# A change to a kernel

A Trainium2 kernel in Tile. Each change is traced through the code before it is run; then its result is given, and at the end why.

## The inputs

From the reference program:

~~~python
D_MODEL = 1024
BATCH = 1
SEQ = 2048
DEPTH = 2
GRID_W = 64
CTX_LEN = 256
D_CHUNK = D_MODEL // 4
D_ATTN = D_MODEL // 2
D_LRU = D_MODEL // 4
D_MIX = D_CHUNK + D_ATTN + D_LRU
CHUNK = 128
A_GROUPS = 4
A_GDIM = D_CHUNK // A_GROUPS
HEAD_DIM = 64
N_HEADS = D_ATTN // HEAD_DIM
N_KV_HEADS = N_HEADS // 4
GQA_GROUP = N_HEADS // N_KV_HEADS
D_KV = N_KV_HEADS * HEAD_DIM
Q_BLOCK = 128
ROPE_THETA = 10000.0
LRU_BLOCKS = 4
LRU_BDIM = D_LRU // LRU_BLOCKS
CONV_W = 4
LRU_C = 8.0
N_DIR = 2
IN_SPLITS = (D_CHUNK, D_CHUNK, D_CHUNK,
             D_ATTN, D_KV, D_KV, D_ATTN,
             D_LRU, D_LRU)
IN_OFFSETS = tuple(int(s) for s in np.cumsum(IN_SPLITS)[:-1])
D_IN = int(sum(IN_SPLITS))
ALPHA = (2.0 * DEPTH) ** 0.25
BETA = (8.0 * DEPTH) ** -0.25
LN_EPS = 1e-6
RMS_EPS = 1e-6
kernel_name = "hybrid_parallel_groups_dit_block"
_first_inputs = setup_inputs
_narrow_inputs = setup_inputs
~~~

The reference program's inputs, by name, type and shape:

~~~text
x: float32 [1, 2048, 1024]
c: float32 [1, 1024]
ctx: float32 [1, 256, 1024]
c_ctx: float32 [1024]
w_ada: float32 [2, 1024, 3072]
b_ada: float32 [2, 3072]
w_in: float32 [2, 1024, 2560]
a_norm_g: float32 [2, 256]
a_norm_b: float32 [2, 256]
a_ws: float32 [2, 4, 128, 128]
a_bs: float32 [2, 4, 128]
q_norm_g: float32 [2, 64]
k_norm_g: float32 [2, 64]
conv_w: float32 [2, 4, 256]
conv_b: float32 [2, 256]
lru_wr: float32 [2, 2, 4, 64, 64]
lru_br: float32 [2, 2, 256]
lru_wi: float32 [2, 2, 4, 64, 64]
lru_bi: float32 [2, 2, 256]
lru_lam: float32 [2, 2, 256]
w_o: float32 [2, 1024, 1024]
ln_g: float32 [2, 1024]
ln_b: float32 [2, 1024]
~~~

## The kernel

This version passes the check below. Parts that the changes do not touch are left out, as marked.

~~~python
import math
from contextlib import ExitStack
import concourse.bass as bass
import concourse.tile as tile
from concourse import mybir
from concourse._compat import with_exitstack
F32 = mybir.dt.float32
F16 = mybir.dt.float16
BF16 = mybir.dt.bfloat16
I32 = mybir.dt.int32
AF = mybir.ActivationFunctionType
OP = mybir.AluOpType
AX = mybir.AxisListType.X
PSUM = bass.MemoryType.PSUM
DRAM = bass.MemoryType.DRAM
D = 1024
KC = 8
SEQ = 2048
CTX = 256
TB = 256
NB = 1 + SEQ // TB
NKT = (CTX + SEQ) // 128
D_IN = 2560
ALPHA = (2.0 * 2) ** 0.25
LN_EPS = 1e-6
RMS_EPS = 1e-6
WS = 256.0
# ... lines 28 to 35 left out
):
    nc = tc.nc
    DEPTH = w_in.shape[0]
    V, S, G, T = nc.vector, nc.scalar, nc.gpsimd, nc.tensor
    cst = ctx.enter_context(tc.tile_pool(name="cst", bufs=1))
    dr = ctx.enter_context(tc.tile_pool(name="dr", bufs=1, space=DRAM))
    idF = cst.tile([128, 128], F32, name="idF")
    with tc.tile_pool(name="io", bufs=1) as p:
        iot = p.tile([128, 128], I32, name="iot")
        G.iota(iot, pattern=[[1, 128]], base=0, channel_multiplier=-1)
        V.tensor_scalar(idF, iot, 0.0, None, op0=OP.is_equal)
    idH = cst.tile([128, 128], F16, name="idH")
# ... lines 48 to 57 left out
    VX = cst.tile([128, NKT, 2, 130], F16, name="VX")
# ... lines 59 to 63 left out
    def rsq(pool, dst, src, scale, eps, n):
        t = pool.tile([128, n], F32, name="rsq_t", tag=f"rsq{n}", bufs=2)
        G.tensor_scalar(t, src, scale, eps, op0=OP.mult, op1=OP.add)
        G.tensor_tensor(dst, t, nhalf[:, :n], op=OP.pow)
    with tc.tile_pool(name="c0", bufs=1) as p, tc.tile_pool(name="c0p", bufs=1, space=PSUM) as pp:
# ... lines 69 to 71 left out
        S.activation(craw, craw, AF.Silu)
        cps = pp.tile([128, 2, KC], F32, name="cps")
        T.transpose(cps.rearrange("p i k -> p (i k)"), craw, idF[:16, :16])
        V.tensor_copy(vcs, cps.rearrange("p i k -> p k i"))
    def ada(l, js):
        with tc.tile_pool(name=f"ada{l}_{js[0]}", bufs=1, reuse_waits="tile") as p, \
                tc.tile_pool(name=f"adap{l}_{js[0]}", bufs=1, space=PSUM, reuse_waits="tile") as pp:
            for j in js:
                acc = pp.tile([2, 2, 512], F32, name="acc", tag="acc", bufs=2)
                for k in range(KC):
# ... lines 82 to 84 left out
                    for n in range(2):
                        T.matmul(acc[:, n], vcs[:, k], w[:, n], start=(k == 0), stop=(k == KC - 1))
                bt = p.tile([2, D], F32, name="bt", tag="bt", bufs=2)
                nc.scalar.dma_start(bt, rows_bcast(b_ada[l, j * D:(j + 1) * D], D, 2))
                row = p.tile([2, D], F32, name="row", tag="row", bufs=2)
                V.scalar_tensor_tensor(row, acc.rearrange("p a b -> p (a b)"), 1.0 if j == 1 else 0.0,
                                       bt, op0=OP.add, op1=OP.add)
                if j == 2:
                    nc.sync.dma_start(gate_d[l], row)
                else:
                    tp = pp.tile([128, KC, 2], F32, name="tp", tag="tp", bufs=2)
                    for k in range(KC):
                        T.transpose(tp[:, k], row[:, k * 128:(k + 1) * 128], idF[:2, :2])
                    V.tensor_copy(adaT[l][j], tp)
    GRP = {"uv": (0, 512), "ag": (512, 512), "kv": (1024, 512), "bg": (1536, 512), "cc": (2048, 512)}
    def load_w(l, g, pool, stage):
        c0, w = GRP[g]
        wh = pool.tile([128, KC, w], F16, name=f"wh_{g}")
        wl = pool.tile([128, KC, w], F16, name=f"wl_{g}")
        Wt[l][g] = (wh, wl)
        for k in range(KC):
            wf = stage()
            nc.sync.dma_start(wf, w_in[l, k * 128:(k + 1) * 128, c0:c0 + w])
            if k % 2:
                S.activation(wh[:, k], wf, AF.Copy, scale=WS)
            else:
                G.tensor_scalar(wh[:, k], wf, WS, 1.0, op0=OP.mult, op1=OP.mult)
            V.scalar_tensor_tensor(wl[:, k], wf, WS, wh[:, k], op0=OP.mult, op1=OP.subtract)
            yield
    Wt = [{} for _ in range(DEPTH)]
    def pump(gens, n):
        while n and gens:
            try:
                next(gens[0])
                n -= 1
            except StopIteration:
                gens.pop(0)
    def layer(l):
        last = l == DEPTH - 1
        x_src = x[0] if l == 0 else x1_d
        c_src = ctxt[0] if l == 0 else c1_d
        x_dst = out[0] if last else x1_d
        QSd = [dr.tile([128, 8, TB], F16, name=f"QSd{l}_{b}") for b in range(NB)]
        SBd = [dr.tile([128, 2, 512], F32, name=f"SBd{l}_{b}") for b in range(NB)]
        YAd = [dr.tile([128, 2, 2, TB], F16, name=f"YAd{l}_{b}") for b in range(NB)]
        LRd = [dr.tile([4, 128, 2, TB], F32, name=f"LRd{l}_{b}") for b in range(NB)]
        full = lambda b: b > 0 or not last
# ... lines 132 to 138 stand in the diff
            zp = st.enter_context(tc.tile_pool(name=f"zp{l}", bufs=1, reuse_waits="tile"))
            pp = st.enter_context(tc.tile_pool(name=f"zps{l}", bufs=1, space=PSUM, reuse_waits="tile"))
            prow = wp.tile([22, 128], F32, name="prow")
            nc.scalar.dma_start(prow[0:4], lru_lam[l].rearrange("d (a p) -> (d a) p", p=128))
            nc.scalar.dma_start(prow[4:8], lru_br[l].rearrange("d (a p) -> (d a) p", p=128))
            nc.scalar.dma_start(prow[8:12], lru_bi[l].rearrange("d (a p) -> (d a) p", p=128))
            nc.scalar.dma_start(prow[12:20], conv_w[l].rearrange("d (a p) -> (d a) p", p=128))
            nc.scalar.dma_start(prow[20:22], conv_b[l].rearrange("(a p) -> a p", p=128))
            tps = pp.tile([128, 512], F32, name="tps", tag="tr", bufs=2)
            T.transpose(tps[:, 0:22], prow, idF[:22, :22])
# ... lines 149 to 152 left out
            t1 = wp.tile([128, 4], F32, name="t1")
            t2 = wp.tile([128, 4], F32, name="t2")
            t3 = wp.tile([128, 4], F32, name="t3")
            S.activation(t0, pc[:, 0:4], AF.Abs)
            S.activation(t0, t0, AF.Exp, scale=-1.0)
            V.tensor_scalar(t1, t0, 2.0, None, op0=OP.add)
            V.reciprocal(t1, t1)
            V.tensor_tensor(t1, t1, t0, op=OP.mult)
            V.tensor_tensor(t2, t1, t1, op=OP.mult)
            V.memset(t3, 1.0 / 17)
            for i in range(7, -1, -1):
                V.tensor_tensor(t3, t3, t2, op=OP.mult)
                V.tensor_scalar(t3, t3, 1.0 / (2 * i + 1), None, op0=OP.add)
            V.tensor_tensor(t3, t3, t1, op=OP.mult)
            V.tensor_scalar(t3, t3, 2.0, None, op0=OP.mult)
            V.tensor_scalar(t0, pc[:, 0:4], -1.0, 0.0, op0=OP.mult, op1=OP.max)
            V.tensor_tensor(t3, t3, t0, op=OP.add)
# ... lines 170 to 172 left out
            for gi, src in enumerate((lru_wr, lru_wi)):
                for d in range(2):
                    for hb in range(2):
                        nc.scalar.dma_start(
                            lwf[hb * 64:(hb + 1) * 64, d, gi, :, hb * 64:(hb + 1) * 64],
                            src[l, d].rearrange("(a h) i j -> h i a j", h=2)[hb])
            lwh = wp.tile([128, 2, 2, 2, 128], F16, name="lwh")
            V.tensor_copy(lwh, lwf)
            lwl = wp.tile([128, 2, 2, 2, 128], F16, name="lwl")
            V.tensor_tensor(lwl, lwf, lwh, op=OP.subtract)
            wsf = zp.tile([128, 4, 128], F32, name="wsf", tag="xm", bufs=2)
            nc.scalar.dma_start(wsf, a_ws[l].rearrange("g p q -> p g q"))
            wsp = pp.tile([128, 512], F32, name="wsp", tag="tr", bufs=2)
            for g in range(4):
                T.transpose(wsp[:, g * 128:(g + 1) * 128], wsf[:, g], idF)
            wsh = wp.tile([128, 4, 128], F16, name="wsh")
            V.tensor_copy(wsh.rearrange("p g q -> p (g q)"), wsp)
            wsl = wp.tile([128, 4, 128], F16, name="wsl")
            V.tensor_tensor(wsl.rearrange("p g q -> p (g q)"), wsp, wsh.rearrange("p g q -> p (g q)"),
                            op=OP.subtract)
            bsr = wp.tile([4, 128], F32, name="bsr")
            nc.scalar.dma_start(bsr, a_bs[l])
            bsp = pp.tile([128, 512], F32, name="bsp", tag="tr", bufs=2)
            T.transpose(bsp[:, 0:4], bsr, idF[:4, :4])
            bs = wp.tile([128, 4], F32, name="bs")
            V.tensor_copy(bs, bsp[:, 0:4])
            ang = wp.tile([128, 256], F32, name="ang")
            nc.scalar.dma_start(ang, rows_bcast(a_norm_g[l], 256))
            anb = wp.tile([128, 256], F32, name="anb")
            nc.scalar.dma_start(anb, rows_bcast(a_norm_b[l], 256))
            gqk = wp.tile([128, 2, 64], F32, name="gqk")
            nc.scalar.dma_start(gqk[:, 0], rows_bcast(q_norm_g[l], 64))
            nc.scalar.dma_start(gqk[:, 1], rows_bcast(k_norm_g[l], 64))
            V.tensor_scalar(gqk[:, 0], gqk[:, 0], 0.125, None, op0=OP.mult)
            gsw = wp.tile([128, 2, 2, 2, 16], F32, name="gsw")
            gq5 = gqk.rearrange("p a (h s f) -> p a h s f", h=2, s=2)
# ... lines 209 to 238 stand in the diff
            def lru(b):
                n = TB
                rx = rxb[b]
                xr = zp.tile([128, 2, n], F32, name="xr", tag="xr")
                for cc in range(2):
                    V.tensor_scalar(xr[:, cc], rx[:, cc, 0:n], pc[:, 12 + cc:13 + cc], pc[:, 20 + cc:21 + cc],
                                    op0=OP.mult, op1=OP.add)
                    for j in range(1, 4):
                        i = 12 + 2 * j + cc
                        V.scalar_tensor_tensor(xr[:, cc], rx[:, cc, j:j + n], pc[:, i:i + 1], xr[:, cc],
                                               op0=OP.mult, op1=OP.add)
                xrh = zp.tile([128, 2, n], F16, name="xrh", tag="xrh")
# ... lines 251 to 256 stand in the diff
                        ps = pp.tile([128, 2, n], F32, name="gps", tag="zc", bufs=2)
                        g = zp.tile([128, 2, n], F32, name=f"gt{gi}", tag=f"gt{gi}", bufs=1 + gi)
                        for cc in range(2):
                            hh, ll = lwh[:, d, gi, cc], lwl[:, d, gi, cc]
# ... lines 261 to 269 stand in the diff
                                        op0=OP.mult, op1=OP.mult)
                    th = zp.tile([128, 2, n], F32, name="th", tag="th")
                    S.activation(th, r, AF.Tanh)
                    a = zp.tile([128, 2, n], F32, name="lra", tag="lra", bufs=2)
                    S.activation(a, r, AF.Exp, scale=-1.0)
                    S.activation(r, a, AF.Square)
                    V.scalar_tensor_tensor(th, r, 1.0, th, op0=OP.add, op1=OP.mult)
                    S.activation(th, th, AF.Sqrt)
                    G.tensor_tensor(ig, ig, xr, op=OP.mult)
                    bx = ig
                    V.tensor_tensor(bx, th, ig, op=OP.mult)
                    if d == 0:
                        h = zp.tile([128, 2, n], F32, name="hf", tag="hf")
                        hc = zp.tile([128, 2], F32, name="hc", tag="hc", bufs=2)
                        for cc in range(2):
                            V.tensor_tensor_scan(h[:, cc], a[:, cc], bx[:, cc],
                                                 0.0 if b == 0 else hfl[cc], op0=OP.mult, op1=OP.add)
                            hfl[cc] = hc[:, cc:cc + 1]
                        V.tensor_copy(hc, h[:, :, n - 1])
                        if full(b):
# ... lines 290 to 448 stand in the diff
                rt = zp.tile([128, 2, 10], F32, name="rt", tag="rt")
                G.tensor_scalar(rt[:, :, h0:], ss[:, :, h0:], 1.0 / 64, RMS_EPS * WS * WS, op0=OP.mult, op1=OP.add)
                G.tensor_tensor(rs[:, :, h0:], rt[:, :, h0:],
# ... lines 452 to 460 stand in the diff
                    if b == 0:
                        if full(b):
# ... lines 463 to 474 stand in the diff
                        for (a0, a1, i) in ((0, 8, 0), (8, 10, 1)):
# ... lines 476 to 511 stand in the diff
            for b in order:
                bs_ = slice(b * TB, (b + 1) * TB)
# ... lines 514 to 521 stand in the diff
                        V.tensor_tensor_scan(hb[:, ::-1], lr[:, 2, ::-1], lr[:, 3, ::-1], hbl[cc],
                                             op0=OP.mult, op1=OP.add)
                        hbl[cc] = hb[:, 0:1]
                    G.tensor_tensor(lr[:, 0], lr[:, 0], hb, op=OP.add)
                    G.tensor_tensor(lr[:, 0], lr[:, 0], lr[:, 1], op=OP.mult)
                    S.activation(YC[:, 0, cc, bs_], lr[:, 0], AF.Copy, scale=ysc(b))
                    V.scalar_tensor_tensor(YC[:, 1, cc, bs_], lr[:, 0], ysc(b), YC[:, 0, cc, bs_],
                                           op0=OP.mult, op1=OP.subtract)
                    yield
        def att_phase():
            st = ExitStack()
            p = st.enter_context(tc.tile_pool(name=f"ap{l}", bufs=1, reuse_waits="tile"))
            wp = st.enter_context(tc.tile_pool(name=f"aw{l}", bufs=1, reuse_waits="tile"))
            YC = wp.tile([128, 2, 2, CTX + SEQ], F16, name="YC")
            pp = st.enter_context(tc.tile_pool(name=f"aps{l}", bufs=1, space=PSUM, reuse_waits="tile"))
            OH = wp.tile([128, KC, D], F16, name="OH")
            OL = wp.tile([128, KC, D], F16, name="OL")
            def wo_prep():
                for k in range(KC):
                    wf = p.tile([128, D], F32, name="wof", tag="xw", bufs=2)
                    nc.sync.dma_start(wf, w_o[l, k * 128:(k + 1) * 128])
                    yield
                    S.activation(OH[:, k], wf, AF.Copy, scale=WS)
                    V.scalar_tensor_tensor(OL[:, k], wf, WS, OH[:, k], op0=OP.mult, op1=OP.subtract)
                    yield
            gB = wp.tile([128, 2, D], F32, name="gB")
            for i in range(2 if full(0) else 1):
# ... lines 549 to 554 left out
            units = [(b, h) for b in range(1, NB) for h in range(8)]
            if full(0):
# ... lines 557 to 561 left out
            def load(b):
                QS = p.tile([128, 8, TB], F16, name="aQS", tag="aQS", bufs=2)
                nc.sync.dma_start(QS, QSd[b])
                QB = p.tile([65, 8, TB], F16, name="aQB", tag="aQB", bufs=2)
                nc.sync.dma_start(QB[0:64], QSd[b][0:64])
                blk[b] = (QS, QB)
            def load_sb(b):
                sb = p.tile([128, 2, 512], F32, name="asb", tag="asb", bufs=2)
                nc.sync.dma_start(sb, SBd[b])
                sbs[b] = sb
            def load_ya(b):
                ya = p.tile([128, 2, 2, TB], F16, name="aya", tag="aya", bufs=2)
                nc.sync.dma_start(ya, YAd[b])
                yas[b] = ya
            def maxp(u):
# ... lines 577 to 579 left out
                QS, QB = blk[b]
                kv = h // 4
# ... lines 582 to 602 left out
            def ada_dve(l2):
                one = p.tile([128, 1], F32, name="one", tag="one")
                V.memset(one, 1.0)
                for j in (1, 0, 2):
                    nci = 1 if (j == 2 and l2 == DEPTH - 1) else 2
                    gt = p.tile([128, 2, KC], F32, name="agt", tag="agt")
                    for h in range(2):
                        c0 = j * D + h * 512
# ... lines 611 to 645 left out
                    gs = p.tile([16, 128], F32, name="ags", tag="ags")
# ... lines 647 to 651 left out
            def scores(u, j):
                b, h = units[u]
                QS, QB = blk[b]
                kv = h // 4
# ... lines 656 to 660 left out
                for i in range(2):
                    kt = 2 * j + i
# ... lines 663 to 670 left out
            def attend(u, j):
                b, h = units[u]
                kv = h // 4
                npr = NKT // 2 if b else 1
                if j == 0:
                    pvs[u] = pp.tile([128, 2, 130], F32, name="pv", tag="pv", bufs=2)
                pv = pvs[u]
                Ph, Pl = pls.pop((u, j))
                for i in range(2):
                    kt = 2 * j + i
                    for t in range(2):
                        ts = slice(t * 128, (t + 1) * 128)
# ... lines 683 to 706 left out
            def wo(b):
# ... lines 708 to 710 left out
                ya = yas.pop(b)
                ci = 0 if b else 1
                src = x_src[(b - 1) * TB:b * TB] if b else c_src
                dst = x_dst[(b - 1) * TB:b * TB] if b else c1_d
                yt = p.tile([128, 2, 4, TB], F16, name="yt", tag="yt", bufs=1)
                for c2 in range(2):
# ... lines 717 to 721 left out
                    cs = slice(2 * c2, 2 * c2 + 2)
# ... lines 723 to 732 left out
                for t in range(2):
                    ts = slice(t * 128, (t + 1) * 128)
# ... lines 735 to 752 left out
                    mv = p.tile([128, 2], F32, name="amv", tag="amv", bufs=2)
                    V.bn_aggr(mv, st6)
                    rv = p.tile([128, 1], F32, name="arv", tag="arv", bufs=2)
# ... lines 756 to 758 left out
                    S.activation(r, r, AF.Identity, bias=nm, scale=rv)
                    G.tensor_tensor(r, r, lng, op=OP.mult)
                    G.tensor_tensor(r, r, lnb, op=OP.add)
                    nc.scalar.dma_start(dst[ts], r)
                    yield
# ... lines 764 to 766 left out
            steps = [(u, j) for u, (b, h) in enumerate(units) for j in range(NKT // 2 if b else 1)]
            mx = [maxp(u) for u in range(len(units))]
            def upto(u):
                while len(units) - len(mx) <= u and mx:
                    try:
                        next(mx[0])
                    except StopIteration:
                        mx.pop(0)
            fill = []
            rights = ExitStack()
            lrp = rights.enter_context(tc.tile_pool(name=f"lr{l}", bufs=1, side="right", reuse_waits="tile"))
            def fill_main():
                back, prep = lru_back(lrp, YC), wo_prep()
                for a in back:
                    yield
                    if next(prep, None) is None:
                        yield
                rights.close()
                for a in prep:
                    yield
                if not last:
                    wpool = wst.enter_context(tc.tile_pool(name=f"wpre{l}", bufs=1, side="right",
                                                           reuse_waits="tile"))
                    for a in ada_dve(l + 1):
                        yield
                    for g in PRE:
                        for a in load_w(l + 1, g, wpool, lambda: p.tile([128, 512], F32, name="wfp",
                                                                        tag="xw", bufs=2)):
                            yield
                            yield
            fill = [fill_main()]
            with tc.manual_schedule(engines={nc.tensor.engine}):
                upto(1)
                due = 0.0
                for s in range(len(steps) + LAG):
                    if s < len(steps):
# ... lines 803 to 806 left out
                        if len(units) - len(mx) < u + LOOK:
# ... lines 808 to 810 left out
                            pump(mx, n)
                    if s >= LAG:
                        attend(*steps[s - LAG])
                    pump(wos, 1)
                    if s % 3 or s < 60:
                        pump(fill, 1)
                pump(fill, 1000)
                pump(wos, 1000)
            st.close()
# ... lines 820 to 826 stand in the diff
        with ExitStack() as lctx:
            layer(l)
_INS = ['x', 'c', 'ctx', 'c_ctx', 'w_ada', 'b_ada', 'w_in', 'a_norm_g', 'a_norm_b', 'a_ws', 'a_bs',
        'q_norm_g', 'k_norm_g', 'conv_w', 'conv_b', 'lru_wr', 'lru_br', 'lru_wi', 'lru_bi', 'lru_lam',
        'w_o', 'ln_g', 'ln_b']
_OUTS = [((1, 2048, 1024), 'float32')]
def rope_table(n=SEQ, grid_w=64, theta=10000.0, nf=16):
# ... lines 834 to 837 left out
    for half, idx in enumerate((pos // grid_w, pos % grid_w)):
        ang = idx.astype(np.float32)[:, None] * inv
        co, si = np.cos(ang), np.sin(ang)
# ... lines 841 to 843 left out
def kernel(**inputs):
# ... lines 845 to 851 left out
    for name in _INS + ["rope"]:
        a = rope_table() if name == "rope" else _np.ascontiguousarray(inputs[name])
        arrays[f"in_{name}_dram"] = a
        args.append(nc.dram_tensor(f"in_{name}_dram", a.shape, _mybir.dt.from_np(a.dtype), kind="ExternalInput").ap())
    for i, (shape, dtype) in enumerate(_OUTS):
        dt = _mybir.dt.from_np(_np.dtype(dtype))
        args.append(nc.dram_tensor(f"out_{i}_dram", shape, dt, kind="ExternalOutput").ap())
# ... lines 859 to 862 left out
~~~

## The check

Each version is built for the chip and then run in the instruction-level simulator with its race detector on. The run must end, and the outputs must be finite and agree with the reference within bounds. A version can fail by a data race, a semaphore race, a deadlock, NaN or inf, wrong values, a read of memory that it has not written, or a refusal by the build. The simulator fills memory that was never written with NaN and refuses most reads of bytes that still belong to an earlier tile. Tile gives a tile its slot at its first write; tiles of one tag take their slots in the order in which the code first writes them, while other ready work may be reordered; a deadlock over slots is found when the kernel is built. The race detector takes semaphore waits and drains, with what follows from them, as order. Queue order serves between TensorE's matmuls and transposes, except in the row-tile case below; on another engine it does not order a compute instruction's write after an earlier compute instruction's read, whatever the distance. It also counts as data races, when nothing orders them, two engines on one PSUM bank and 32-partition quadrant, reads included; two matmuls from different row tiles of one tiling mode into one bank and quadrant; and two Pool instructions in which different Q7 cores both read or both write the same 16 partitions, the cores being counted from each operand's start partition. A wait on an engine's compute instruction covers its earlier compute instructions. Most reads of SBUF or PSUM bytes last written under another tensor's name are refused, padding included.

## Change 1, to the kernel above

~~~diff
--- before.py
+++ after.py
@@ -132,7 +132,7 @@
         ysc = lambda b: 2.0 ** -4 if b else 2.0 ** -8
         lp = lctx.enter_context(tc.tile_pool(name=f"lp{l}", bufs=1))
         hbl = [None, None]
-        hb0 = lp.tile([128, 2, TB], F32, name="hb0")
+        hbc = lp.tile([128, 2], F32, name="hbc")
         def z_phase():
             st = ExitStack()
             wp = st.enter_context(tc.tile_pool(name=f"zw{l}", bufs=1, reuse_waits="tile"))
@@ -209,30 +209,29 @@
             for a in range(2):
                 for s in range(2):
                     V.tensor_copy(gsw[:, a, :, s], gq5[:, a, :, 1 - s])
-            stg = ["gt0", "gt1", "lra", "th", "xr", "hf", "sag", "sg"]
+            stg = ["gt0", "gt1", "lra", "th", "xr", "hf", "sag", "sg", "sbg"]
             cnt = [0]
             def stage():
                 t = stg[cnt[0] % len(stg)]
                 cnt[0] += 1
-                return zp.tile([128, 512], F32, name="wf", tag=t, bufs=2 if t in ("gt1", "lra") else 1)
-            order = ["cc", "uv", "ag", "kv", "bg"]
+                return zp.tile([128, 512], F32, name="wf", tag=t, bufs=2 if t in ("gt1", "lra", "sag") else 1)
+            order = ["cc", "ag", "kv", "uv", "bg"]
             def ada_gate():
                 for h in range(2):
                     ps = pp.tile([2, 512], F32, name="gtp", tag="zps", bufs=4)
                     c0 = 2 * D + h * 512
                     for k in range(KC):
-                        w = stage()
+                        w = zp.tile([128, 512], F32, name="wga", tag="xm", bufs=2)
                         nc.sync.dma_start(w, w_ada[l, k * 128:(k + 1) * 128, c0:c0 + 512])
+                        yield
                         T.matmul(ps, vcs[:, k], w, start=(k == 0), stop=(k == KC - 1))
-                    bt = stage()[0:2]
+                    bt = zp.tile([2, 512], F32, name="gbt", tag="sbg")
                     nc.sync.dma_start(bt, rows_bcast(b_ada[l, c0:c0 + 512], 512, 2))
                     V.tensor_tensor(bt, bt, ps, op=OP.add)
                     nc.sync.dma_start(gate_d[l][:, h * 512:(h + 1) * 512], bt)
             for i, g in enumerate(order):
                 if g not in Wt[l]:
                     pump([load_w(l, g, wp, stage)], 100)
-                if l == 0 and i == 1:
-                    ada_gate()
             W = Wt[l]
             rxb = [None] * NB
             hfl = [None, None]
@@ -251,6 +250,8 @@
                 V.tensor_copy(xrh, xr)
                 xrl = zp.tile([128, 2, n], F16, name="xrl", tag="xrl")
                 V.tensor_tensor(xrl, xr, xrh, op=OP.subtract)
+                yield
+                yield
                 for d in range(2):
                     gt = []
                     for gi in range(2):
@@ -261,9 +262,11 @@
                             T.matmul(ps[:, cc], hh, xrh[:, cc], start=True, stop=False)
                             T.matmul(ps[:, cc], hh, xrl[:, cc], start=False, stop=False)
                             T.matmul(ps[:, cc], ll, xrh[:, cc], start=False, stop=True)
+                        for cc in range(2):
                             i = 4 + 4 * gi + 2 * d + cc
                             S.activation(g[:, cc], ps[:, cc], AF.Sigmoid, bias=pc[:, i:i + 1])
                         gt.append(g)
+                        yield
                     r, ig = gt
                     for cc in range(2):
                         G.tensor_scalar(r[:, cc], r[:, cc], sp[:, 2 * d + cc:2 * d + cc + 1], 1.0,
@@ -290,159 +293,108 @@
                             nc.sync.dma_start(LRd[b][0], h)
                     else:
                         if b == 0:
-                            hb = hb0
                             for cc in range(2):
-                                V.tensor_tensor_scan(hb[:, cc, ::-1], a[:, cc, ::-1], bx[:, cc, ::-1], 0.0,
+                                V.tensor_tensor_scan(th[:, cc, ::-1], a[:, cc, ::-1], bx[:, cc, ::-1], 0.0,
                                                      op0=OP.mult, op1=OP.add)
-                                hbl[cc] = hb[:, cc, 0:1]
+                                hbl[cc] = hbc[:, cc:cc + 1]
+                            V.tensor_copy(hbc, th[:, :, 0])
+                            if full(b):
+                                nc.sync.dma_start(LRd[b][2], th)
                         else:
                             nc.sync.dma_start(LRd[b][2], a)
                             nc.sync.dma_start(LRd[b][3], bx)
             n = TB
+            IW = 1.0 / WS
             xT = {}
+            side = []
+            def start(g):
+                if next(g, 0) is None:
+                    side.append(g)
+            def tick():
+                for g in list(side):
+                    if next(g, 0) == 0:
+                        side.remove(g)
             def prep(b):
                 ci = 0 if b else 1
                 src = x_src[(b - 1) * TB:b * TB] if b else c_src
                 xh = zp.tile([128, KC, n], F16, name="xh", tag="xh", bufs=2)
                 xl = zp.tile([128, KC, n], F16, name="xl", tag="xl", bufs=2)
-                xT[b] = (xh, xl)
                 xn = []
                 for t in range(2):
                     xt = zp.tile([128, D], F32, name="xn", tag="xn", bufs=2)
                     nc.sync.dma_start(xt, src[t * 128:(t + 1) * 128])
                     xn.append(xt)
+                yield
+                yield
                 for k2 in range(KC // 2):
+                    yield
                     tr = pp.tile([128, 2, n], F32, name="tr", tag="tr", bufs=2)
                     xm = zp.tile([128, 2, n], F32, name="xm", tag="xm", bufs=2)
                     for i in range(2):
                         k = 2 * k2 + i
                         for t in range(2):
                             T.transpose(tr[:, i, t * 128:(t + 1) * 128], xn[t][:, k * 128:(k + 1) * 128], idF)
+                    for i in range(2):
+                        k = 2 * k2 + i
                         S.activation(xm[:, i], tr[:, i], AF.Identity, bias=adaT[l][0][:, k, ci:ci + 1],
                                      scale=adaT[l][1][:, k, ci:ci + 1])
                     ks = slice(2 * k2, 2 * k2 + 2)
                     G.tensor_scalar(xh[:, ks], xm, 1.0, 1.0, op0=OP.mult, op1=OP.mult)
                     V.tensor_tensor(xl[:, ks], xm, xh[:, ks], op=OP.subtract)
-            border = list(range(NB)) if full(0) else [1, 0] + list(range(2, NB))
-            prep(border[0])
-            for bi, b in enumerate(border):
-                ci = 0 if b else 1
-                xh, xl = xT.pop(b)
-                def nat(t, g, c0=0):
-                    wh, wl = W[g]
-                    w = 512 - c0
-                    ps = pp.tile([128, 512], F32, name="zps", tag="zps", bufs=4)
-                    ts = slice(t * 128, (t + 1) * 128)
-                    for k in range(KC):
-                        T.matmul(ps[:, :w], xh[:, k, ts], wh[:, k, c0:], start=(k == 0), stop=False)
-                        T.matmul(ps[:, :w], xh[:, k, ts], wl[:, k, c0:], start=False, stop=False)
-                        T.matmul(ps[:, :w], xl[:, k, ts], wh[:, k, c0:], start=False, stop=(k == KC - 1))
-                    return ps
-                IW = 1.0 / WS
-                rx = zp.tile([128, 2, n + 3], F32, name="rx", tag="rx", bufs=2)
-                rxb[b] = rx
-                sg = zp.tile([128, 2, n], F32, name="sg", tag="sg")
-                for cc in range(4 if full(b) else 2):
-                    ps = pp.tile([128, n], F32, name="cps", tag="zc", bufs=2)
-                    cs = slice(cc * 128, (cc + 1) * 128)
-                    wh, wl = W["cc"]
-                    for k in range(KC):
-                        T.matmul(ps, wh[:, k, cs], xh[:, k], start=(k == 0), stop=False)
-                        T.matmul(ps, wh[:, k, cs], xl[:, k], start=False, stop=False)
-                        T.matmul(ps, wl[:, k, cs], xh[:, k], start=False, stop=(k == KC - 1))
-                    if cc < 2:
-                        S.activation(rx[:, cc, 2:2 + n], ps, AF.Copy, scale=IW)
-                    else:
-                        S.activation(sg[:, cc - 2], ps, AF.Silu, scale=IW)
-                if full(b):
-                    nc.sync.dma_start(LRd[b][1], sg)
-                if b <= 1:
-                    V.memset(rx[:, :, 0:2], 0.0)
-                else:
-                    V.tensor_copy(rx[:, :, 0:2], rxb[b - 1][:, :, n:n + 2])
-                    V.tensor_copy(rxb[b - 1][:, :, n + 2:n + 3], rx[:, :, 2:3])
-                if b == 0 or b == NB - 1:
-                    V.memset(rx[:, :, n + 2:n + 3], 0.0)
-                if bi == 1 - full(0):
-                    lru(0)
-                if b >= 2:
-                    lru(b - 1)
-                if b == NB - 1:
-                    lru(b)
-                if full(b):
-                    uv = zp.tile([128, 2, 512], F32, name="uv", tag="uv")
+                xT[b] = (xh, xl)
+            def nat(xT_b, t, g, c0=0):
+                xh, xl = xT_b
+                wh, wl = W[g]
+                w = 512 - c0
+                ps = pp.tile([128, 512], F32, name="zps", tag="zps", bufs=4)
+                ts = slice(t * 128, (t + 1) * 128)
+                for k in range(KC):
+                    T.matmul(ps[:, :w], xh[:, k, ts], wh[:, k, c0:], start=(k == 0), stop=False)
+                    T.matmul(ps[:, :w], xh[:, k, ts], wl[:, k, c0:], start=False, stop=False)
+                    T.matmul(ps[:, :w], xl[:, k, ts], wh[:, k, c0:], start=False, stop=(k == KC - 1))
+                return ps
+            def gmlp(b, uv, sag):
+                mv = zp.tile([128, 2, 2], F32, name="mv", tag="mv")
+                for t in range(2):
+                    s6 = zp.tile([128, 6], F32, name="s6", tag="s6", bufs=2)
+                    V.bn_stats(s6, uv[:, t, 256:512])
+                    V.bn_aggr(mv[:, t], s6)
+                rv = zp.tile([128, 2], F32, name="rv", tag="rv")
+                rsq(zp, rv, mv[:, :, 1], 1.0, LN_EPS, 2)
+                for t in range(2):
+                    V.tensor_scalar(uv[:, t, 256:512], uv[:, t, 256:512], mv[:, t, 0:1], rv[:, t:t + 1],
+                                    op0=OP.subtract, op1=OP.mult)
+                vv = uv[:, :, 256:512]
+                G.tensor_tensor(vv, vv, ang[:, None, :].to_broadcast([128, 2, 256]), op=OP.mult)
+                G.tensor_tensor(vv, vv, anb[:, None, :].to_broadcast([128, 2, 256]), op=OP.add)
+                vh = zp.tile([128, 2, 256], F16, name="vh", tag="vh")
+                G.tensor_scalar(vh, vv, 1.0, 1.0, op0=OP.mult, op1=OP.mult)
+                vl = zp.tile([128, 2, 256], F16, name="vl", tag="vl")
+                V.tensor_tensor(vl, vv, vh, op=OP.subtract)
+                G.tensor_tensor(sag, sag, uv[:, :, 0:256], op=OP.mult)
+                for _ in range(3):
+                    yield
+                ga = pp.tile([128, 4, 2, 64], F32, name="ga", tag="zps", bufs=4)
+                for g in range(4):
+                    gs = slice(g * 64, (g + 1) * 64)
+                    T.matmul(ga[:, g], wsh[:, g], vh[:, :, gs], start=True, stop=False)
+                    T.matmul(ga[:, g], wsh[:, g], vl[:, :, gs], start=False, stop=False)
+                    T.matmul(ga[:, g], wsl[:, g], vh[:, :, gs], start=False, stop=True)
+                for g in range(4):
+                    gs = slice(g * 64, (g + 1) * 64)
+                    V.scalar_tensor_tensor(sag[:, :, gs], ga[:, g], bs[:, g:g + 1], sag[:, :, gs],
+                                           op0=OP.add, op1=OP.mult)
+                yield
+                yield
+                yt = pp.tile([128, 2, n], F32, name="yt", tag="tr", bufs=2)
+                for cc in range(2):
                     for t in range(2):
-                        ps = nat(t, "uv")
-                        S.activation(uv[:, t], ps, AF.Gelu_apprx_tanh, scale=IW)
-                    mv = zp.tile([128, 2, 2], F32, name="mv", tag="mv")
-                    for t in range(2):
-                        s6 = zp.tile([128, 6], F32, name="s6", tag="s6", bufs=2)
-                        V.bn_stats(s6, uv[:, t, 256:512])
-                        V.bn_aggr(mv[:, t], s6)
-                    rv = zp.tile([128, 2], F32, name="rv", tag="rv")
-                    rsq(zp, rv, mv[:, :, 1], 1.0, LN_EPS, 2)
-                    for t in range(2):
-                        V.tensor_scalar(uv[:, t, 256:512], uv[:, t, 256:512], mv[:, t, 0:1], rv[:, t:t + 1],
-                                        op0=OP.subtract, op1=OP.mult)
-                    vv = uv[:, :, 256:512]
-                    G.tensor_tensor(vv, vv, ang[:, None, :].to_broadcast([128, 2, 256]), op=OP.mult)
-                    G.tensor_tensor(vv, vv, anb[:, None, :].to_broadcast([128, 2, 256]), op=OP.add)
-                    vh = zp.tile([128, 2, 256], F16, name="vh", tag="vh")
-                    G.tensor_scalar(vh, vv, 1.0, 1.0, op0=OP.mult, op1=OP.mult)
-                    vl = zp.tile([128, 2, 256], F16, name="vl", tag="vl")
-                    V.tensor_tensor(vl, vv, vh, op=OP.subtract)
-                if bi + 1 < NB:
-                    prep(border[bi + 1])
-                qk = [zp.tile([128, 10, 64], F32, name=f"qk{t}", tag="qk", bufs=2) for t in range(2)]
-                ss = zp.tile([128, 2, 10], F32, name="ss", tag="ss")
-                if full(b):
-                    sag = zp.tile([128, 2, 256], F32, name="sag", tag="sag")
-                    for t in range(2):
-                        ps = nat(t, "ag")
-                        S.activation(sag[:, t], ps[:, 0:256], AF.Silu, scale=IW)
-                        S.copy(qk[t][:, 0:4].rearrange("p a b -> p (a b)"), ps[:, 256:512])
-                    ga = pp.tile([128, 4, 2, 64], F32, name="ga", tag="zps", bufs=4)
-                    for g in range(4):
-                        gs = slice(g * 64, (g + 1) * 64)
-                        T.matmul(ga[:, g], wsh[:, g], vh[:, :, gs], start=True, stop=False)
-                        T.matmul(ga[:, g], wsh[:, g], vl[:, :, gs], start=False, stop=False)
-                        T.matmul(ga[:, g], wsl[:, g], vh[:, :, gs], start=False, stop=True)
-                    G.tensor_tensor(sag, sag, uv[:, :, 0:256], op=OP.mult)
-                    for g in range(4):
-                        gs = slice(g * 64, (g + 1) * 64)
-                        V.scalar_tensor_tensor(sag[:, :, gs], ga[:, g], bs[:, g:g + 1], sag[:, :, gs],
-                                               op0=OP.add, op1=OP.mult)
-                    yt = pp.tile([128, 2, n], F32, name="yt", tag="tr", bufs=2)
-                    for cc in range(2):
-                        for t in range(2):
-                            T.transpose(yt[:, cc, t * 128:(t + 1) * 128], sag[:, t, cc * 128:(cc + 1) * 128], idF)
-                    ya = zp.tile([128, 2, 2, n], F16, name="ya", tag="ya")
-                    S.activation(ya[:, 0], yt, AF.Copy, scale=ysc(b))
-                    V.scalar_tensor_tensor(ya[:, 1], yt, ysc(b), ya[:, 0], op0=OP.mult, op1=OP.subtract)
-                    nc.sync.dma_start(YAd[b], ya)
-                for t in range(2):
-                    kt = 2 * b + t
-                    c0 = 0 if full(b) else 256
-                    ps = nat(t, "kv", c0)
-                    o = 256 - c0
-                    if full(b):
-                        S.copy(qk[t][:, 4:10].rearrange("p a b -> p (a b)"), ps[:, 0:384])
-                    else:
-                        S.copy(qk[t][:, 8:10].rearrange("p a b -> p (a b)"), ps[:, 0:128])
-                    pv = ps[:, o + 128:o + 256].rearrange("p (a b) -> p a b", b=64)
-                    S.activation(VX[:, kt, :, 64:128], pv, AF.Copy, scale=IW)
-                    V.scalar_tensor_tensor(VX[:, kt, :, 0:64], pv, IW, VX[:, kt, :, 64:128],
-                                           op0=OP.mult, op1=OP.subtract)
-                    h0 = 0 if full(b) else 8
-                    sq = zp.tile([128, 10, 64], F32, name="sq", tag="t1")
-                    S.activation(sq[:, h0:], qk[t][:, h0:], AF.Square)
-                    V.tensor_reduce(ss[:, t, h0:], sq[:, h0:], axis=AX, op=OP.add)
-                if full(b):
-                    for t in range(2):
-                        sbg = zp.tile([128, 512], F32, name="sbg", tag="sbg")
-                        ps = nat(t, "bg")
-                        S.activation(sbg, ps, AF.Silu, scale=IW)
-                        nc.sync.dma_start(SBd[b][:, t], sbg)
+                        T.transpose(yt[:, cc, t * 128:(t + 1) * 128], sag[:, t, cc * 128:(cc + 1) * 128], idF)
+                ya = zp.tile([128, 2, 2, n], F16, name="ya", tag="ya")
+                S.activation(ya[:, 0], yt, AF.Copy, scale=ysc(b))
+                V.scalar_tensor_tensor(ya[:, 1], yt, ysc(b), ya[:, 0], op0=OP.mult, op1=OP.subtract)
+                nc.sync.dma_start(YAd[b], ya)
+            def heads(b, qk, ss):
                 h0 = 0 if full(b) else 8
                 nh = 10 - h0
                 rs = zp.tile([128, 2, 10], F32, name="rs", tag="rs")
@@ -452,9 +404,9 @@
                                 nhalf[:, 0:2 * nh].rearrange("p (a b) -> p a b", a=2), op=OP.pow)
                 if full(b):
                     QS = zp.tile([128, 8, n], F16, name="QS", tag="QS")
+                kcs, qcs = [], []
                 for t in range(2):
                     q = qk[t]
-                    kt = 2 * b + t
                     qn = q[:, h0:]
                     V.tensor_tensor(qn, qn, rs[:, t, h0:, None].to_broadcast([128, nh, 64]), op=OP.mult)
                     t1 = zp.tile([128, 10, 64], F32, name="t1", tag="t1")
@@ -463,12 +415,12 @@
                             V.tensor_tensor(t1[:, 0:8], q[:, 0:8], gqk[:, 0:1].to_broadcast([128, 8, 64]), op=OP.mult)
                         V.tensor_tensor(t1[:, 8:10], q[:, 8:10], gqk[:, 1:2].to_broadcast([128, 2, 64]), op=OP.mult)
                     else:
-                        rp = zp.tile([128, 2, 64], F32, name="rp", tag="rp", bufs=2)
+                        rp = zp.tile([128, 2, 64], F32, name="rp", tag="rp")
                         r0 = (b - 1) * TB + t * 128
-                        nc.scalar.dma_start(rp, rope[r0:r0 + 128])
-                        ct = zp.tile([128, 2, 64], F32, name="ct", tag="ct", bufs=2)
+                        nc.sync.dma_start(rp, rope[r0:r0 + 128])
+                        ct = zp.tile([128, 2, 64], F32, name="ct", tag="ct")
                         G.tensor_tensor(ct, rp[:, 0:1].to_broadcast([128, 2, 64]), gqk, op=OP.mult)
-                        sn = zp.tile([128, 2, 64], F32, name="sn", tag="sn", bufs=2)
+                        sn = zp.tile([128, 2, 64], F32, name="sn", tag="sn")
                         G.tensor_tensor(sn, rp[:, 1:2].to_broadcast([128, 2, 64]),
                                         gsw.rearrange("p a h s f -> p a (h s f)"), op=OP.mult)
                         t2 = zp.tile([128, 10, 64], F32, name="t2", tag="t2")
@@ -476,36 +428,128 @@
                             w = a1 - a0
                             V.tensor_tensor(t1[:, a0:a1], q[:, a0:a1], ct[:, i:i + 1].to_broadcast([128, w, 64]),
                                             op=OP.mult)
-                            qv = q[:, a0:a1].rearrange("p a (h s f) -> p (a h) s f", h=2, s=2)
-                            t2v = t2[:, a0:a1].rearrange("p a (h s f) -> p a h s f", h=2, s=2)
+                            qv = q[:, a0:a1].rearrange("p a (h s f) -> p a h s f", h=2, s=2)
+                            tv = t2[:, a0:a1].rearrange("p a (h s f) -> p a h s f", h=2, s=2)
                             snv = sn[:, i].rearrange("p (h s f) -> p h s f", h=2, s=2)
                             for s in range(2):
-                                G.tensor_tensor(
-                                    t2[:, a0:a1].rearrange("p a (h s f) -> p a h s f", h=2, s=2)[:, :, :, s],
-                                    q[:, a0:a1].rearrange("p a (h s f) -> p a h s f", h=2, s=2)[:, :, :, 1 - s],
-                                    snv[:, None, :, s].to_broadcast([128, w, 2, 16]), op=OP.mult)
+                                G.tensor_tensor(tv[:, :, :, s], qv[:, :, :, 1 - s],
+                                                snv[:, None, :, s].to_broadcast([128, w, 2, 16]), op=OP.mult)
                         V.tensor_tensor(t1, t1, t2, op=OP.add)
-                    kc = zp.tile([128, 2, 3, 64], F16, name="kc", tag="kc")
+                    kc = zp.tile([128, 2, 3, 64], F16, name="kc", tag="kc", bufs=2)
                     V.tensor_copy(kc[:, :, 0:2], t1[:, 8:10, None].to_broadcast([128, 2, 2, 64]))
                     V.tensor_tensor(kc[:, :, 2], t1[:, 8:10], kc[:, :, 0], op=OP.subtract)
+                    kcs.append(kc)
                     if full(b):
-                        qc = zp.tile([128, 8, 2, 64], F16, name="qc", tag="qc")
+                        qc = zp.tile([128, 8, 2, 64], F16, name="qc", tag="qc", bufs=2)
                         V.tensor_copy(qc[:, :, 0], t1[:, 0:8])
                         V.tensor_tensor(qc[:, :, 1], t1[:, 0:8], qc[:, :, 0], op=OP.subtract)
+                        qcs.append(qc)
+                yield
+                yield
+                for t in range(2):
+                    yield
+                    kt = 2 * b + t
                     ts = slice(t * 128, (t + 1) * 128)
-                    if full(b):
-                        qp = pp.tile([128, 8, 128], F16, name="qp", tag="tr", bufs=2)
-                        for h in range(8):
-                            T.transpose(qp[:, h], qc[:, h].rearrange("p a b -> p (a b)"), idH)
-                        S.copy(QS[:, :, ts], qp)
+                    kc = kcs[t]
                     kp = pp.tile([128, 2, 2, 128], F16, name="kp", tag="tr", bufs=2)
                     for j in range(2):
                         T.transpose(kp[:, 0, j], kc[:, j, 0:2].rearrange("p a b -> p (a b)"), idH)
                         T.transpose(kp[0:64, 1, j], kc[:, j, 2], idH)
                     S.copy(KK[:, :, kt], kp[:, 0])
                     S.copy(KB[0:64, :, kt], kp[0:64, 1])
+                    if full(b):
+                        qp = pp.tile([128, 8, 128], F16, name="qp", tag="tr", bufs=2)
+                        for h in range(8):
+                            T.transpose(qp[:, h], qcs[t][:, h].rearrange("p a b -> p (a b)"), idH)
+                        S.copy(QS[:, :, ts], qp)
                 if full(b):
                     nc.sync.dma_start(QSd[b], QS)
+            def block(b, bi):
+                xh, xl = xTb = xT.pop(b)
+                if bi + 1 < NB:
+                    start(prep(border[bi + 1]))
+                rx = zp.tile([128, 2, n + 3], F32, name="rx", tag="rx", bufs=2)
+                rxb[b] = rx
+                sg = zp.tile([128, 2, n], F32, name="sg", tag="sg")
+                wh, wl = W["cc"]
+                for cc in range(4 if full(b) else 2):
+                    ps = pp.tile([128, n], F32, name="cps", tag="zc", bufs=2)
+                    cs = slice(cc * 128, (cc + 1) * 128)
+                    for k in range(KC):
+                        T.matmul(ps, wh[:, k, cs], xh[:, k], start=(k == 0), stop=False)
+                        T.matmul(ps, wh[:, k, cs], xl[:, k], start=False, stop=False)
+                        T.matmul(ps, wl[:, k, cs], xh[:, k], start=False, stop=(k == KC - 1))
+                    if cc < 2:
+                        S.activation(rx[:, cc, 2:2 + n], ps, AF.Copy, scale=IW)
+                    else:
+                        S.activation(sg[:, cc - 2], ps, AF.Silu, scale=IW)
+                    if cc == 1:
+                        if b <= 1:
+                            V.memset(rx[:, :, 0:2], 0.0)
+                        else:
+                            V.tensor_copy(rx[:, :, 0:2], rxb[b - 1][:, :, n:n + 2])
+                            V.tensor_copy(rxb[b - 1][:, :, n + 2:n + 3], rx[:, :, 2:3])
+                        if b == 0 or b == NB - 1:
+                            V.memset(rx[:, :, n + 2:n + 3], 0.0)
+                        if bi == 1 - full(0):
+                            start(lru(0))
+                        if b >= 2:
+                            start(lru(b - 1))
+                    if cc % 2:
+                        tick()
+                if full(b):
+                    nc.sync.dma_start(LRd[b][1], sg)
+                qk = [zp.tile([128, 10, 64], F32, name=f"qk{t}", tag="qk", bufs=2) for t in range(2)]
+                ss = zp.tile([128, 2, 10], F32, name="ss", tag="ss")
+                if full(b):
+                    sag = zp.tile([128, 2, 256], F32, name="sag", tag="sag", bufs=2)
+                    for t in range(2):
+                        ps = nat(xTb, t, "ag")
+                        S.activation(sag[:, t], ps[:, 0:256], AF.Silu, scale=IW)
+                        S.copy(qk[t][:, 0:4].rearrange("p a b -> p (a b)"), ps[:, 256:512])
+                        tick()
+                if b == NB - 1:
+                    start(lru(b))
+                h0 = 0 if full(b) else 8
+                for t in range(2):
+                    kt = 2 * b + t
+                    c0 = 0 if full(b) else 256
+                    ps = nat(xTb, t, "kv", c0)
+                    o = 256 - c0
+                    S.copy(qk[t][:, (4 if full(b) else 8):10].rearrange("p a b -> p (a b)"), ps[:, 0:o + 128])
+                    pv = ps[:, o + 128:o + 256].rearrange("p (a b) -> p a b", b=64)
+                    S.activation(VX[:, kt, :, 64:128], pv, AF.Copy, scale=IW)
+                    V.scalar_tensor_tensor(VX[:, kt, :, 0:64], pv, IW, VX[:, kt, :, 64:128],
+                                           op0=OP.mult, op1=OP.subtract)
+                    sq = zp.tile([128, 10, 64], F32, name="sq", tag="t1")
+                    S.activation(sq[:, h0:], qk[t][:, h0:], AF.Square)
+                    V.tensor_reduce(ss[:, t, h0:], sq[:, h0:], axis=AX, op=OP.add)
+                    tick()
+                start(heads(b, qk, ss))
+                if full(b):
+                    uv = zp.tile([128, 2, 512], F32, name="uv", tag="uv")
+                    for t in range(2):
+                        ps = nat(xTb, t, "uv")
+                        S.activation(uv[:, t], ps, AF.Gelu_apprx_tanh, scale=IW)
+                        tick()
+                    start(gmlp(b, uv, sag))
+                    for t in range(2):
+                        sbg = zp.tile([128, 512], F32, name="sbg", tag="sbg")
+                        ps = nat(xTb, t, "bg")
+                        S.activation(sbg, ps, AF.Silu, scale=IW)
+                        nc.sync.dma_start(SBd[b][:, t], sbg)
+                        tick()
+            border = list(range(NB)) if full(0) else [1, 0] + list(range(2, NB))
+            with tc.manual_schedule(engines={nc.tensor.engine}):
+                pump([prep(border[0])], 100)
+                for bi, b in enumerate(border):
+                    if l == 0 and bi == 1:
+                        start(ada_gate())
+                    block(b, bi)
+                    while bi + 1 < NB and border[bi + 1] not in xT:
+                        tick()
+                while side:
+                    tick()
             st.close()
         def lru_back(p, YC):
             order = ([0] if full(0) else []) + list(range(NB - 1, 0, -1))
@@ -514,8 +558,8 @@
                 for cc in range(2):
                     lr = p.tile([128, 4, TB], F32, name="lr", tag="lr", bufs=2)
                     if b == 0:
-                        nc.sync.dma_start(lr[:, 0:2], LRd[b][0:2, :, cc].rearrange("a p t -> p a t"))
-                        hb = hb0[:, cc]
+                        nc.sync.dma_start(lr[:, 0:3], LRd[b][0:3, :, cc].rearrange("a p t -> p a t"))
+                        hb = lr[:, 2]
                     else:
                         nc.sync.dma_start(lr, LRd[b][:, :, cc].rearrange("a p t -> p a t"))
                         hb = p.tile([128, TB], F32, name="hb", tag=f"hb{cc}", bufs=2)
@@ -820,7 +864,7 @@
         z_phase()
         wst.close()
         att_phase()
-    PRE = ("cc", "uv")
+    PRE = ("cc", "ag")
     wst = ExitStack()
     ada(0, (0, 1))
     for l in range(DEPTH):
~~~

### Trace

1. Hunks in order.
- `hb0` [128,2,TB] gives way to `hbc` [128,2] in `lp`.
- `stg` gains tag "sbg"; "sag" gets bufs=2; the weight order changes; `ada_gate` becomes a generator, with `w` on tag "xm" (bufs=2) and `bt` on tag "sbg".
- `lru` gains yields; the sigmoids move after the matmuls; the b==0 reverse scan writes `th`, copies into `hbc`, stores `LRd[0][2]`.
- `prep`, `gmlp` and `heads` become generators driven by `start`/`tick`; `xT[b]` is set at the end of `prep`.
- `rp`, `ct`, `sn` drop to bufs=1; `kc`, `qc` rise to 2; their transposes are deferred.
- `block` and the block loop run under `manual_schedule` for TensorE.
- `lru_back` loads planes 0:3 for b==0; `PRE` becomes ("cc","ag").

2. Generator mechanics. `start` runs to the first yield; `tick` advances each entry of `side` once, in list order, and removes it on exhaustion. A full block ticks at cc=1 (T1), cc=3 (T2), ag (T3, T4), kv (T5, T6), uv (T7, T8), bg (T9, T10). `prep` has 6 yields: T1 reaches the second, T2 the yield of k2=0, and T3 to T6 run bodies k2=0..3. `xT[next]` is set at T6, before the next `xT.pop`. For the short block (last layer, b=0) there are three ticks, and the `while ... not in xT` loop supplies the remaining three.

3. `ada_gate` against `prep` on tag "xm", layer 0. The start at bi=1 loads w0 and yields. `side` then holds heads(0), gmlp(0), ada_gate, prep(2). Each tick emits matmul k, then loads w(k+1). Writes on "xm": w0, w1 (T1), w2 (T2), w3, xm0 (T3), w4, xm1 (T4). xm0 needs w2's slot, freed by matmul k=2, emitted earlier in T3. w4 needs w3's slot, freed by matmul k=3, emitted just before in T4. xm1 needs xm0's slot, whose readers `G.tensor_scalar(xh...)` and `V.tensor_tensor(xl...)` were emitted in T3. Each wait points backwards in program order, so no cycle forms on this tag.

4. The long-lived `gtp` tile on "zps" (bufs=4). It is first written at T1 of block 1 and held until T8, where k=7 and `V.tensor_tensor(bt, bt, ps)` are emitted. Does a later "zps" tile wait for it? After gtp come `ga` of gmlp(0) and the nat tiles. gmlp(0) starts after T8 of block 0; T9 and T10 pass yields 2 and 3, so `ga` is written at T1 of block 1, ahead of ada_gate in the list. Order of first writes: ga, gtp, ag0, ag1, kv0, kv1, uv0, uv1. If slots come from a free pool, three slots serve the nat tiles, each released by ScalarE reads emitted directly after its matmuls. If slots rotate strictly, the fourth tile after gtp, kv1, takes gtp's slot; kv1's matmuls stand in TensorE order before T6, while gtp's release needs the matmuls of T6 to T8, which would be a cycle. The Trainium skill's Tile page speaks of slot allocation from a free pool. The stated behaviour is a slot given at first write with first writes in code order, which fits the free pool; under that the suspicion closes, with some doubt remaining.

5. `bt` on "sbg" (bufs=1). For h=0 it is written at T8 of block 1, read by the add and the `gate_d` store, all emitted together; the previous `sbg` tile, from block 0, has its store emitted already. The second gtp starts at T9 and ends at T6 of block 2, with the same pattern. `gate_d` is read only in `att_phase`.

6. `lru` timing. Yields: 2 plus 4. Started before T1, it passes yield 2 at T1, runs d0/gi0 at T2, d0/gi1 at T3, the d0 tail and d1/gi0 at T4, d1/gi1 at T5, and the d1 tail at T6. `xr` (bufs=1) is last read at T6. In block NB-1=8, `start(lru(8))` comes after T4 while lru(7) is still open. It writes new `xr`, `xrh`, `xrl` at once: `V.tensor_scalar(xr[:, cc], ...)` needs the only "xr" slot, held by lru(7)'s `xr`.

7. Who releases lru(7)'s `xr`? Its last reader is `G.tensor_tensor(ig, ig, xr)` for d=1, emitted at T6. That needs `ig` from the d1/gi1 sigmoid, after matmuls emitted at T5 that read lru(7)'s `xrh` and `xrl`. Those matmuls sit in TensorE order after kv0's nat, and need a "zc" slot, free by then. VectorE is not in the manual schedule, so the blocked `xr` write of lru(8) can be placed later while other ready VectorE work proceeds. TensorE up to T5 needs nothing from lru(8). At T5 lru(8) only passes its second yield. At T6 lru(7) emits its tail, then lru(8) emits matmuls needing the new `xrh`. The chain is T5 matmuls, sigmoid, G product, new `xr`, new `xrh`, T6 matmuls, all forward in TensorE order. Tags gt0, th, lra, hf are first written by lru(7) before lru(8). `hfl` is set at T4 by lru(7) and read at T8 by lru(8). Acyclic.

8. Last layer, border [1,0,2,...]. `bi == 1 - full(0)` gives bi=1, so lru(0) starts in block 0 and takes T1 to T3 plus three extra ticks, six in all, finishing before block 2 starts lru(1). `rx` (bufs=2): rx1, rx0, then rx2 takes rx0's slot, whose reads were emitted at the start of lru(0). rx3 needs rx1's slot, last read at `start(lru(1))` in block 2. The count holds.

9. `heads` overlap in that layer. heads(1) starts after T6: T7 yield 2, T8 loop yield, T9 t=0, T10 t=1 and done. That corrects step 3: heads(0) has already left `side`, which changes no order there. heads(0) starts after the third tick, gets three extra ticks (t=0 done), and finishes t=1 at T1 of block 2, long before heads(2) writes `kc`. Tag "t1": `sq` tiles and `t1` tiles are consumed where emitted. `kc`, `qc` hold two tiles each, matching bufs=2.

10. gmlp(b) spills into the next block: `ga` at T1, `yt` at T3. `sag` of the next block is written before T3, hence the second buffer; `uv`, `vh`, `vl` are released by T1. "tr" tiles are each written and read within one tick.

11. New data paths. The reverse scan overwrites `th` after `bx = th*ig` has read it; `hbc` takes column 0, the former `hb[:, cc, 0:1]`. `LRd[0][2]` is written under `full(0)` and read only when 0 is in `order`. `ps[:, 0:o + 128]` gives 384 or 128 columns, as before. `PRE` groups are found through `Wt`. `th[:, :, 0]` is an SBUF operand on VectorE, legal.

12. SBUF space. Growth per partition: sag +2048 B, kc +768 B, qc +2048 B; shrinkage: hb0 about 2040 B, rp/ct/sn 1536 B. Net about +1.3 KiB; the total cannot be formed, since lines with allocations are left out. PSUM stays at tr 2, zc 2, zps 4, eight banks.

13. Weighing. No certain fault was found. The riskiest points are gtp held across nat tiles on "zps", closed by three remaining slots each freed right after its matmuls, and `start(lru(b))` overlapping lru(7) on single-buffer `xr`, closed because lru(7)'s release depends only on TensorE work emitted by T5. Remaining risks are a slot deadlock at build, then SBUF space. A pass is the likelier result.

Verdict before the run: it passes the check (chance of passing: 62 in 100).

### Result

The version passed the check.

## Why change 1 passed

A near version read memory that it had not written, or went out of bounds:

~~~text
RuntimeError: Attempt to read data for sbuf tensor xh_21833 (id: 2503) accessed memory that's potentially conflicting with
  - xh_21300 (line 321, id: 2452)
~~~

From that version to this one:

~~~diff
--- before.py
+++ after.py
@@ -254,7 +254,4 @@
                 yield
                 for d in range(2):
-                    if d:
-                        yield
-                        yield
                     gt = []
                     for gi in range(2):
@@ -266,7 +263,9 @@
                             T.matmul(ps[:, cc], hh, xrl[:, cc], start=False, stop=False)
                             T.matmul(ps[:, cc], ll, xrh[:, cc], start=False, stop=True)
+                        for cc in range(2):
                             i = 4 + 4 * gi + 2 * d + cc
                             S.activation(g[:, cc], ps[:, cc], AF.Sigmoid, bias=pc[:, i:i + 1])
                         gt.append(g)
+                        yield
                     r, ig = gt
                     for cc in range(2):
@@ -321,5 +320,4 @@
                 xh = zp.tile([128, KC, n], F16, name="xh", tag="xh", bufs=2)
                 xl = zp.tile([128, KC, n], F16, name="xl", tag="xl", bufs=2)
-                xT[b] = (xh, xl)
                 xn = []
                 for t in range(2):
@@ -337,4 +335,6 @@
                         for t in range(2):
                             T.transpose(tr[:, i, t * 128:(t + 1) * 128], xn[t][:, k * 128:(k + 1) * 128], idF)
+                    for i in range(2):
+                        k = 2 * k2 + i
                         S.activation(xm[:, i], tr[:, i], AF.Identity, bias=adaT[l][0][:, k, ci:ci + 1],
                                      scale=adaT[l][1][:, k, ci:ci + 1])
@@ -342,4 +342,5 @@
                     G.tensor_scalar(xh[:, ks], xm, 1.0, 1.0, op0=OP.mult, op1=OP.mult)
                     V.tensor_tensor(xl[:, ks], xm, xh[:, ks], op=OP.subtract)
+                xT[b] = (xh, xl)
             def nat(xT_b, t, g, c0=0):
                 xh, xl = xT_b
~~~

The weakest place is the hand-over of `xh`/`xl` from the generator `prep` to the next `block`. Tile orders a read only after writes the code emitted before it, so `prep` must finish before `xT.pop(b)`. After `start`, `prep` needs six ticks, and ticks 3 to 6 write k2=0..3. A full block gives ten ticks. The last layer's context block (b=0, not `full`) gives three: one at cc=1 and two in the kv loop.

Two lines keep it right. `xT[b] = (xh, xl)` is the last line of `prep`, and `while bi + 1 < NB and border[bi + 1] not in xT: tick()` supplies the three missing ticks.

The near version set `xT[b]` at the top of `prep`, so that loop never ticked. Block 2 of the last layer then emitted matmuls on `xh[:, k]` for all eight k with only k=0,1 written. With bufs=2 the other bytes still belonged to an earlier `xh`, likely block 1's, which fits `xh_21833` against `xh_21300`. The tick count comes from the code; the refusal comes from the message. The original kernel also set `xT[b]` early, but there `prep` was a plain call that ran to its end.

On a chip. No chip run of this version is shown, and a pass in the simulator leaves that open.

The trace in hindsight. Step 2 decided it: six ticks needed, three given in the short block, three from the `while` loop. Step 13 ranked `gtp` and `xr` as riskiest and left this hand-over out. Two statements were false. The first is in step 3, "`side` then holds heads(0), gmlp(0), ada_gate, prep(2)"; heads(0) ends at T10 of block 0, as step 9 corrected. The second is in step 4, which has each nat tile released by ScalarE reads: the kv tiles are also read on VectorE, by `V.scalar_tensor_tensor(VX[:, kt, :, 0:64], pv, ...)`, emitted right after the same matmuls, so the conclusion stands. The pass settles the doubts of steps 4, 7 and 12: no slot deadlock on "zps" or "xr" at build, and SBUF fits. Step 5's "`gate_d` is read only in `att_phase`" rested on left-out lines. Steps 4, 7 and 8 rested on assumed slot and scheduling behaviour.

To carry over. When a producer becomes a generator advanced by ticks, count its yields against the ticks of the shortest path through the consumer loop. Where a drain loop is keyed on the handle, check that the handle is published only after the last write is emitted.
